# A change to a kernel

A Trainium2 kernel in Tile. Each change is traced through the code before it is run; then its result is given, and at the end why.

## The inputs

From the reference program:

~~~python
D_MODEL = 1024
BATCH = 1
SEQ = 512
DEPTH = 1
CHUNK = 64
N_LEFT_CHUNKS = 8
BAND = (N_LEFT_CHUNKS + 1) * CHUNK
ATT_HEADS = 8
ATT_HEAD_DIM = 64
D_ATT = ATT_HEADS * ATT_HEAD_DIM
D_CONV = D_MODEL // 2
CONV_WIDTH = 3
MAX_REL = 128
N_REL = 2 * MAX_REL + 1
EPS = 1e-6
NEG_BIG = -1e30
IN_SIZES = (D_ATT, D_ATT, D_ATT, D_ATT, D_CONV, D_CONV, D_CONV, D_CONV, D_MODEL, D_MODEL)
IN_COLS = sum(IN_SIZES)
IN_SPLITS = tuple(int(s) for s in np.cumsum(IN_SIZES)[:-1])
DEPTH_2 = 2
HEAD_DIM = 128
N_HEADS_A = 4
A_WIDTH = N_HEADS_A * HEAD_DIM
IDX_HEADS = 8
IDX_DIM = 64
IDX_TOPK_MAX = 256
N_HEADS_B = 4
GLA_DK = 64
GLA_DV = 128
GLA_GATE_RANK = 16
GLA_TAU = 16.0
B_WIDTH = N_HEADS_B * GLA_DV
N_HEADS_C = 8
C_WIDTH = N_HEADS_C * HEAD_DIM
SB_QBLOCK = 128
ROPE_THETA = 500000.0
ROPE_FRACTION = 4
D_FF = 4 * D_MODEL
N_EVEN = (DEPTH_2 + 1) // 2
N_ODD = DEPTH_2 // 2
AB_PROJ = sum(AB_SIZES)
_drawn_inputs = setup_inputs
def setup_inputs(seed=0):
    out = dict(first_inputs(seed))
    for name, value in second_inputs(seed + 1).items():
        if name != "x":
            out[name + "_2"] = value
    return out
def setup_inputs(seed=0):
    import zlib
    import numpy as np
    out = dict(_drawn_inputs(seed))
    spreads = {}
    factors = {'rel_bias': 4.642,
     'conv_b': 4.54,
     'gq_a_2': 8.0,
     'gk_a_2': 8.0,
     'b_gate_2': 2.978,
     'g_gla_2': 6.639,
     'gq_c_2': 8.0,
     'gk_c_2': 8.0}
    for name, (base, spread) in spreads.items():
        noise = np.random.default_rng([zlib.crc32(name.encode()), seed]).standard_normal(out[name].shape)
        drawn = base * np.exp(spread * noise) if base else spread * noise
        out[name] = __import__('jax').numpy.asarray(drawn.astype(out[name].dtype))
    for name, factor in factors.items():
        out[name] = (out[name] * factor).astype(out[name].dtype)
    return out
~~~

## The kernel

This version passes the check below. Parts that the changes do not touch are left out, as marked.

~~~python
from contextlib import ExitStack
import numpy as np
import concourse.bass as bass
import concourse.tile as tile
from concourse import mybir
from concourse.masks import make_identity
F32 = mybir.dt.float32
F32R = mybir.dt.float32r
U8 = mybir.dt.uint8
I32 = mybir.dt.int32
AF = mybir.ActivationFunctionType
ALU = mybir.AluOpType
AX = mybir.AxisListType
P = 128
T = 512
NT = T // P
D = 1024
KD = D // P
EPS = 1e-6
NEG = -1e30
RSQRT_MAGIC = float(0x5F3759DF)
# ... lines 22 to 43 stand in the diff
        def slot(name, dt=F32, tag="s"):
            return sp.tile([P, T], dt, tag=tag, bufs=SLOTS[tag], name=uid(name))
        def psum(name, tag="mm", shape=(P, T)):
            return pp.tile(list(shape), F32, tag=tag, bufs=BANKS[tag], name=uid(name))
        def tiny(name, n=16, tag="t16", bufs=24):
            return tp.tile([P, n], F32, tag=tag, bufs=bufs, name=uid(name))
        def first():
            return tc.high_priority(3000)
        def dump(name, tiles):
            if dbg is not None and name in dbg:
                for i, t_ in enumerate(tiles):
                    nc.sync.dma_start(dbg[name][i], t_)
        def heads(ap, n=4):
            return ap.rearrange("p (h d) -> p h d", h=n)
        xin = A["x"]
# ... lines 59 to 67 left out
        def col(name, i=0):
            o = CV[name][0] + i
            return vec[:, o:o + 1]
# ... lines 71 to 73 left out
        ident = cp.tile([P, P], F32, name="ident")
        make_identity(nc, ident)
        ones = cp.tile([P, 1], F32, name="ones")
        DVE.memset(ones, 1.0)
        ps = psum("warm", "acc")
# ... lines 79 to 87 left out
        DVE.tensor_tensor(gqk, col("gqc"), col("gkc"), op=ALU.mult)
# ... lines 89 to 101 left out
        def split(src, scale=None, tag="s", cols=slice(0, T)):
            hi = slot("hi", F32R, tag)
            lo = slot("lo", F32R, tag)
            if scale is None:
                ACT.activation(hi[:, cols], src[:, cols], AF.Copy)
                DVE.tensor_tensor(lo[:, cols], src[:, cols], hi[:, cols].bitcast(F32), op=ALU.subtract)
            else:
                ACT.activation(hi, src, AF.Copy, scale=scale)
                DVE.scalar_tensor_tensor(lo, src, scale, hi.bitcast(F32), op0=ALU.mult, op1=ALU.subtract)
            return hi, lo
        def scores(ps, q, k):
            PE.matmul(ps, q[0], k[0], start=True, stop=False)
            PE.matmul(ps, q[0], k[1], start=False, stop=False)
            PE.matmul(ps, q[1], k[0], start=False, stop=True)
        def split_w(raw, w, pieces=1):
            kd = raw.shape[1]
            hi = wp.tile([P, kd, w], F32R, tag="whi", bufs=3, name=uid("whi"))
            lo = wp.tile([P, kd, w], F32R, tag="wlo", bufs=3, name=uid("wlo"))
# ... lines 120 to 127 left out
            raw = wp.tile([P, kd, w], F32, tag="raw", bufs=2, name=uid("raw"))
# ... lines 129 to 135 left out
        def later(f):
            pending.append(f)
        def run_pending(last=None):
# ... lines 139 to 142 left out
            with first():
                if last is None:
                    for f in todo:
                        f()
                else:
                    with tc.issue_after(last.ins):
# ... lines 149 to 156 stand in the diff
                if ln[2] > 0:
                    continue
                with tc.issue_after(last.ins):
                    try:
                        n = next(ln[0])
                        ln[2] = ln[1] if n is None else n
                    except StopIteration:
                        lanes.remove(ln)
# ... lines 165 to 173 stand in the diff
                        lanes.remove(ln)
        def fm_tile(hi, lo, mt, xs, evac, i):
            kd = len(xs)
            ps = psum("fm")
            for k in range(kd):
                wh, wl = hi[:, k, mt:mt + P], lo[:, k, mt:mt + P]
                xh, xl = xs[k]
                PE.matmul(ps, wh, xh, start=k == 0, stop=False)
                PE.matmul(ps, wh, xl, start=False, stop=False)
                last = PE.matmul(ps, wl, xh, start=False, stop=k == kd - 1)
# ... lines 184 to 187 left out
        def proj_fm(W, r0, c0, ncols, xs, evac):
            kd = len(xs)
            w = 1024 // kd
            for ch in range(0, ncols, 2 * w):
                cw = min(2 * w, ncols - ch)
                raw = load_raw(kd, cw, (0, W[r0:r0 + kd * P, c0 + ch:c0 + ch + cw]))
                for hf in range(0, cw, w):
                    hi, lo = split_w(raw[:, :, hf:hf + w], w)
# ... lines 196 to 198 left out
        def proj_tok(W, r0, c0, xs, evac, tts=range(NT), pieces=1):
            kd = len(xs)
            pss = {tt: psum("tk") for tt in tts}
            for k0 in range(0, kd, 4):
                raw = load_raw(4, 512, (0, W[r0 + k0 * P:r0 + (k0 + 4) * P, c0:c0 + 512]), pieces=pieces)
                for k2 in range(0, 4, 2):
                    hi, lo = split_w(raw[:, k2:k2 + 2, :], 512, 2 if pieces > 1 and k0 + k2 == 0 else 1)
# ... lines 206 to 222 left out
        class SumSq:
# ... lines 224 to 226 left out
            def add(self, x, scale=1.0):
                if self.n == 0:
                    ACT.activation(self.acc, x, AF.Square, scale=scale)
                else:
                    sq = slot("sq", tag="sq")
# ... lines 232 to 240 left out
        def bcast(c4, name, tag="mm"):
# ... lines 242 to 244 left out
            t_ = slot(name)
# ... lines 246 to 252 left out
        def blk(t_, j):
            return t_[:, j * P:(j + 1) * P]
        def transpose_blocks(s, kmax, eng):
            ps = transposed([(kb, blk(s, kb)) for kb in range(kmax // P)])
            t_ = slot("pTs", tag="pTs")
# ... lines 258 to 265 left out
        def load_step(k):
            ps = transposed([(tt, blk(xblk[k], tt)) for tt in range(NT)], ("S0", "S1", "pT", "acc")[k % 4])
            t_ = "x" if k < 4 else "o"
            hi, lo = slot("hi", F32R, t_), slot("lo", F32R, t_)
# ... lines 270 to 274 left out
            with tc.issue_after(act.ins):
                if k == 0:
                    ACT.activation(sq0, xblk[k], AF.Square)
                else:
                    sq = slot("sq", tag="sq")
# ... lines 280 to 282 left out
        def norm_steps():
            for k in range(2, KD):
                load_x(k)
            for k in range(2, KD):
                with first():
                    load_step(k)
                yield
            s0 = tiny("s0", NT)
            DVE.reduce_sum(s0, heads(sq0), axis=AX.X)
            mean_rsqrt(r0, s0, NT, D)
            yield 16
            r0b = box["r0b"] = bcast(r0, "r0b", "acc")
            for k in range(KD):
                DVE.tensor_tensor(xf[k], xf[k], r0b, op=ALU.mult)
                xn[k] = split(xf[k], col("norm_g", k))
                yield 2
        W = A["w_in"]
        box = {}
        vtok = [None] * NT
# ... lines 302 to 314 stand in the diff
        gen = proj_tok(W, 0, 1024, xu, ev_v, pieces=4)
        with tc.issue_after(act[0].ins):
            next(gen)
        drain(gen)
        drain(proj_fm(W, 0, 0, 512, xu, ev_q))
        finish_lanes()
        drain(proj_fm(W, 0, 512, 512, xn, ev_k))
        with tc.issue_after(box["v"].ins):
            gab = cp.tile([P, 3 * P], F32, name="gab")
            nc.scalar.dma_start(gab, A["gab"])
            ropeA = cp.tile([P, NT, 2, 32], F32, name="ropeA")
# ... lines 326 to 337 stand in the diff
            bias = []
            for h2 in range(4):
                rv = slot("biasr", tag="g")
                for j in range(2):
                    h = 2 * h2 + j
                    nc.scalar.dma_start(rv[:, j * 256:(j + 1) * 256],
                                        bass.AP(tensor=rb.tensor, offset=rb.offset + h * NRB, ap=[[1, P], [1, 256]]))
                b = slot("bias", tag="go")
                DVE.tensor_copy(heads(b, 2), heads(rv, 2)[:, :, ::-1])
                for j in range(2):
                    DVE.memset(b[0:64, j * 256 + 192:(j + 1) * 256], NEG)
                    bias.append(b[:, j * 256:(j + 1) * 256])
        att = []
        def band_attention():
            units = [(tt, h) for tt in range(NT) for h in range(8)]
            st, pts, pa, sums = {}, {}, {}, {}
            for i in range(len(units) + 3):
                if i < len(units):
                    tt, h = units[i]
# ... lines 357 to 366 stand in the diff
                    DVE.tensor_tensor_reduce(out=s[:, kmax - near:kmax], in0=ps[:, kmax - near:kmax],
                                             in1=bias[h][:, 256 - near:], scale=1.0, scalar=-3e38,
                                             op0=ALU.add, op1=ALU.max, accum_out=m1)
                    nm = tiny("nm", 1)
                    if kmax > near:
                        m2 = tiny("m2", 1)
                        DVE.tensor_scalar(s[:, :kmax - near], ps[:, :kmax - near], col("rbc", h), -3e38,
# ... lines 374 to 377 left out
                    ACT.activation(s[:, :kmax], s[:, :kmax], AF.Exp, bias=nm, accum_out=sums[tt][:, h:h + 1])
                if 0 <= i - 2 < len(units):
                    pts[i - 2] = transpose_blocks(st.pop(i - 2), (units[i - 2][0] + 1) * P, ACT if i % 2 else DVE)
                if 0 <= i - 3:
                    tt, h = units[i - 3]
                    pT = pts.pop(i - 3)
                    if h == 0:
                        pa[tt] = psum("pa", "acc")
                    for kb in range(tt + 1):
                        PE.matmul(pa[tt][:, h * 64:(h + 1) * 64], blk(pT, kb), vtok[kb][:, h * 64:(h + 1) * 64],
                                  start=kb == 0, stop=kb == tt)
                    if h == 7:
                        rs = tp.tile([P, 8], F32, tag="sum8r", bufs=2, name=uid("rs"))
                        DVE.reciprocal(rs, sums[tt])
                        a = slot("att", tag="att")
                        DVE.tensor_tensor(heads(a, 8), heads(pa[tt], 8), rs[:, :, None].to_broadcast([P, 8, 64]),
                                          op=ALU.mult)
                        att.append(a)
                yield
        weave(band_attention(), 3, 2)
        gcs, vc = [None] * 4, [None] * 4
        def ev_gc(i, ps):
# ... lines 400 to 406 stand in the diff
            ACT.activation(a, cu[:, 2:], AF.Identity, scale=col("conv_w", 8 + i), bias=col("conv_b", i))
            DVE.scalar_tensor_tensor(a, cu[:, 1:T + 1], col("conv_w", 4 + i), a, op0=ALU.mult, op1=ALU.add)
            DVE.scalar_tensor_tensor(a, cu[:, 0:T], col("conv_w", i), a, op0=ALU.mult, op1=ALU.add)
            vc[i] = a
        def ev_gb(i, ps):
# ... lines 412 to 421 left out
        def ev_zc(i, ps):
            z = silu(ps)
            POOL.tensor_tensor(z, z, vc[i], op=ALU.mult)
# ... lines 425 to 438 left out
        for c in range(4):
# ... lines 440 to 450 left out
            drain(proj_fm(W, 0, 5120 + 256 * c, 256, xn, lambda i, ps, gv=gv: ev_ga(i, ps, gv, "isc")))
            drain(proj_fm(A["w_att_out"], 0, 256 * c, 256, atx, ev_ya))
            drain(proj_fm(A["w_conv_out"], 0, 256 * c, 256, cvx, ev_yc))
# ... lines 454 to 496 left out
        drain(proj_fm(A["w_out"], 0, 0, 1024, mx, ev_x1))
        W = A["w_in_ab"]
        ISQ = float(P) ** -0.5
        def rope(v, nh, tab, tt, half):
            vv = heads(v, nh)[:, :, 0:2 * half].rearrange("p h (a b) -> p h a b", a=2)
            cs = tab[:, tt, 0, :].rearrange("p (a b) -> p a b", a=2)[:, None, :, :].to_broadcast([P, nh, 2, half])
            sn = tab[:, tt, 1, :].rearrange("p (a b) -> p a b", a=2)[:, None, :, :].to_broadcast([P, nh, 2, half])
            t1 = tp.tile([P, nh, 2, half], F32, tag="rope", bufs=4, name=uid("rp"))
            t2 = tp.tile([P, nh, 2, half], F32, tag="rope", bufs=4, name=uid("rp"))
            POOL.tensor_tensor(t1, vv, cs, op=ALU.mult)
            POOL.tensor_tensor(t2, vv[:, :, ::-1, :], sn, op=ALU.mult)
            POOL.tensor_tensor(vv, t1, t2, op=ALU.add)
        def to_fm(tiles, tts, res, name, scale=1.0, tag="s", parts=False):
            lo, hi = min(tts) * P, (max(tts) + 1) * P
            for i in range(4):
                ps = transposed([(tt, blk(tiles[tt], i)) for tt in tts])
                if parts:
                    res[i] = split(ps, tag=tag, cols=slice(lo, hi))
                else:
                    res[i] = slot(name, tag=tag)
                    ACT.activation(res[i][:, lo:hi], ps[:, lo:hi], AF.Copy, scale=scale)
                yield
        iq, iqT = {}, [None] * 4
        def ev_iq(tt, ps):
            iq[tt] = slot("iq", tag="go")
# ... lines 522 to 528 stand in the diff
        smf = slot("smf", tag="isc")
        sm = slot("sm", tag="isc")
        smv = heads(sm)
        wab = cp.tile([P, NT, 8], F32, name="wab")
        wsg = cp.tile([P, NT, 8], F32, name="wsg")
        ik2 = slot("ik2", tag="isc")
        ikT = []
        def small1():
            ps = transposed([(tt, blk(smf, tt)) for tt in range(NT)])
            ACT.activation(sm, ps, AF.Copy)
            DVE.tensor_scalar(wsg, smv[:, :, 64:72], 0.0, 2.0, op0=ALU.is_ge, op1=ALU.mult)
            DVE.tensor_scalar(wsg, wsg, 1.0, None, op0=ALU.subtract)
            DVE.scalar_tensor_tensor(wab, smv[:, :, 64:72], 0.125 * 8.0 ** -0.5, wsg, op0=ALU.mult, op1=ALU.mult)
            for tt in range(NT):
                d = blk(ik2, tt)
                POOL.tensor_copy(d[:, 0:64], smv[:, tt, 0:64])
                rope(d[:, 0:64], 1, ropeI, tt, 8)
# ... lines 546 to 557 stand in the diff
                ACT.activation(ab, ab, AF.Ln, bias=1.0)
                mn = slot("mn", tag="g")
                DVE.tensor_scalar(mn, pg, col("b_gate", hp), 0.0, op0=ALU.add, op1=ALU.min)
                POOL.tensor_tensor(mn, mn, ab, op=ALU.subtract)
                b = slot("Bc")
                for tt in range(NT):
                    DVE.tensor_tensor_scan(blk(b, tt), ones.to_broadcast([P, P]), blk(mn, tt), 0.0, op0=ALU.mult, op1=ALU.add)
                Bc.append(b)
                yield
        def ev_small(i, ps):
            DVE.tensor_tensor(smf, ps, box["t0b"], op=ALU.mult)
            weave(small1(), 1, 4)
            weave(gates(), 3, 2)
        fm_tile(shi, slo, 0, nx, ev_small, 0)
        qb, kb_ = [None] * 2, [None] * 2
        def ev_qb(i, ps):
            qb[i] = slot("qb")
            DVE.scalar_tensor_tensor(qb[i], ps, 0.125, box["t0b"], op0=ALU.mult, op1=ALU.mult)
        def ev_kb(i, ps):
            kb_[i] = slot("kb")
            DVE.tensor_tensor(kb_[i], ps, box["t0b"], op=ALU.mult)
        drain(proj_fm(W, 0, 2120, 256, nx, ev_qb))
        drain(proj_fm(W, 0, 2376, 256, nx, ev_kb))
        n0 = cp.tile([P, P], F32, name="negm0")
        POOL.memset(n0, 0.0)
        POOL.memset(n0[0:64, 64:128], NEG)
        negm = [n0]
        SIDE = ("S0", "S1", "acc")
        def index_scores():
            n = 0
            for tt in (1, 2, 3):
                kmax = (tt + 1) * P
# ... lines 590 to 600 stand in the diff
                        DVE.tensor_scalar(acc[:, :kmax], rl[:, :kmax], wsg[:, tt, h:h + 1], None, op0=ALU.mult)
                    else:
                        DVE.scalar_tensor_tensor(acc[:, :kmax], rl[:, :kmax], wsg[:, tt, h:h + 1], acc[:, :kmax],
                                                 op0=ALU.mult, op1=ALU.add)
# ... lines 605 to 611 stand in the diff
                while len(negm) <= tt + (tt < 3):
                    yield
                acc = negm[tt]
                for r_ in range(16):
                    m8 = tp.tile([P, 8], F32, tag="m8", bufs=4, name=uid("m8"))
                    DVE.max(out=m8, in_=acc[:, :kmax])
                    DVE.match_replace(out=acc[:, :kmax], in_to_replace=m8, in_values=acc[:, :kmax], imm_value=-3e38)
                    yield
                DVE.tensor_scalar(acc[:, :kmax], acc[:, :kmax], -2e38, NEG, op0=ALU.is_gt, op1=ALU.mult)
        def tok_copy(scale, name, tag="s"):
            res = [None] * NT
            def ev(tt, ps):
# ... lines 624 to 630 stand in the diff
                raw_[tt] = slot(name, tag="go")
                ACT.activation(raw_[tt], ps, AF.Copy, scale=T0[:, tt:tt + 1])
                sq = slot("sq", tag="sq")
                ACT.activation(sq, raw_[tt], AF.Square)
                DVE.reduce_sum(ssq[:, tt, :], heads(sq), axis=AX.X)
                if tt < NT - 1:
                    return
                rs_ = cp.tile([P, NT * 4], F32, name=name + "_rs")
                mean_rsqrt(rs_, ssq.rearrange("p t h -> p (t h)"), NT * 4, P)
# ... lines 640 to 670 stand in the diff
            def upper(ap):
                return ap.rearrange("p b (g a m) -> p b g a m", a=2, m=m)[:, :, :, 1, :]
            bv = v4(Bc[hp])
            dl = slot("dl", tag="g")
            dv = v4(dl)
            ref = bv[:, :, 0, m - 1:m]
            POOL.tensor_tensor(dv, bv, ref[:, :, :, None].to_broadcast([P, T // (2 * m), 2, m]), op=ALU.subtract)
            ACT.activation(dv[:, :, 1, :], dv[:, :, 1, :], AF.Exp, scale=1.0 / 16)
            ACT.activation(dv[:, :, 0, :], dv[:, :, 0, :], AF.Exp, scale=-1.0 / 16)
            POOL.tensor_tensor(dv[:, :, 0, :], dv[:, :, 0, :], v4(kb_[hp])[:, :, 0, :], op=ALU.mult)
            for j in range(2):
                r = slice(j * 64, (j + 1) * 64)
                (DVE if j else POOL).tensor_tensor(yz[r, :, j, :].rearrange("p b (g m) -> p b g m", m=m), upper(heads(dl)[r]),
                                   upper(heads(qb[hp])[r]), op=ALU.mult)
            yield
            ps = gram_bank()
            pv = ps.rearrange("p b (j t) -> p b j t", j=2)
            for b in range(NT):
                PE.matmul(ps[:, b, :], blk(dl, b), yz[:, b, :, :], start=True, stop=True)
# ... lines 690 to 696 stand in the diff
                    for o in range(0, P, 2 * m):
                        ACT.activation(g_[o:o + m, :, o + m:o + 2 * m], pv[o:o + m, :, j, o // 2:o // 2 + m], AF.Copy)
# ... lines 699 to 705 stand in the diff
            for i in range(2):
                next(todo[i])
            for hp in range(2):
                yield from diagonal(hp)
            for i, lv in enumerate(todo):
                drain(lv)
                if i + 2 < len(todo):
# ... lines 713 to 729 stand in the diff
                bl = heads(Bc[hp])
                tot = bl[:, :, P - 1:P]
                et = tp.tile([P, NT, 1], F32, tag="et", bufs=2, name=uid("et"))
                ACT.activation(et, tot, AF.Exp, scale=1.0 / 16)
                ets.append(et)
                ke = slot("ke", tag="g")
                kev = heads(ke)
                POOL.tensor_tensor(kev, tot.to_broadcast([P, NT, P]), bl, op=ALU.subtract)
                ACT.activation(ke, ke, AF.Exp, scale=1.0 / 16)
                POOL.tensor_tensor(ke, ke, kb_[hp], op=ALU.mult)
                yield 8
                ps = transposed([(b, blk(ke, b)) for b in range(NT - 1)])
                kt = slot("keT", tag="go")
                ACT.activation(kt[:, 0:3 * P], ps[:, 0:3 * P], AF.Copy)
                kes.append(kt)
                yield
# ... lines 746 to 763 left out
        def attend():
            units = [(h, tt) for h in range(4) for tt in range(NT)]
            st, pts, po = {}, {}, {}
            for i in range(len(units) + 3):
                if i < len(units):
                    h, tt = units[i]
                    kmax = (tt + 1) * P
                    ps = psum("S", f"S{i % 2}")
                    PE.matmul(ps[:, :kmax], blk(qaT[h], tt), kaT[h][:, :kmax], start=True, stop=True)
                    s = st[i] = slot("S", tag="Ss")
                    m1 = tiny("m1", 1)
                    DVE.tensor_tensor_reduce(out=s[:, :kmax], in0=ps[:, :kmax], in1=negm[tt][:, :kmax], scale=1.0,
                                             scalar=-3e38, op0=ALU.add, op1=ALU.max, accum_out=m1)
                    nm = tiny("nm", 1)
                    DVE.tensor_scalar(nm, m1, -1.0, None, op0=ALU.mult)
                    sm_ = tiny("sum", 1)
                    ACT.activation(s[:, :kmax], s[:, :kmax], AF.Exp, bias=nm, accum_out=sm_)
                    rc = tiny("rc", 1)
                    DVE.reciprocal(rc, sm_)
                    DVE.tensor_scalar(s[:, :kmax], s[:, :kmax], rc, None, op0=ALU.mult)
                if 0 <= i - 2 < len(units):
                    pts[i - 2] = transpose_blocks(st.pop(i - 2), (units[i - 2][1] + 1) * P, ACT)
                if 0 <= i - 3:
                    h, tt = units[i - 3]
                    pT = pts.pop(i - 3)
                    if tt == 0:
                        po[h] = psum("oa", "acc")
                    for kb in range(tt + 1):
                        PE.matmul(blk(po[h], tt), blk(va[kb], h), blk(pT, kb), start=kb == 0, stop=kb == tt)
                    if tt == NT - 1:
                        oax.append(split(po[h], tag="o"))
                yield
        weave(decayed(), 1, 2)
        vb, ev = tok_copy(T0, "vb")
# ... lines 798 to 805 stand in the diff
        def ev_og(tt, ps):
            a = slot("og", tag="g")
            ACT.activation(a, ps, AF.Copy, scale=T0[:, tt:tt + 1])
            g_ = slot("ogs")
            ACT.activation(g_, a, AF.Sigmoid)
            POOL.tensor_tensor(g_, g_, a, op=ALU.mult)
            POOL.tensor_tensor(heads(g_), heads(g_), gab[:, None, 2 * P:3 * P].to_broadcast([P, 4, P]), op=ALU.mult)
            gs[tt] = g_
        drain(proj_tok(W, 0, 3160, nx, ev_og))
        finish_lanes()
        dump("oa", [x_[0].bitcast(F32) for x_ in oax])
        obx = []
        def decay_out():
            pos, ob = [], []
            so, ro = tiny("so", 16), tiny("ro", 16)
            for tt in range(NT):
                po = psum("ob", ("S0", "S1", "acc", "pT")[tt])
                pos.append(po)
                for hp in range(2):
                    if tt:
                        PE.matmul(po[:, 2 * hp * P:(2 * hp + 2) * P], blk(qes[hp], tt), states[hp][tt], start=True,
                                  stop=False)
                    for h in (2 * hp, 2 * hp + 1):
                        PE.matmul(blk(po, h), gatt[h][:, tt, :], blk(vb[tt], h), start=tt == 0,
                                  stop=tt == 0 or h % 2 == 1)
                sq = slot("sq", tag="sq")
                ACT.activation(sq, po, AF.Square)
                DVE.reduce_sum(so[:, tt * 4:(tt + 1) * 4], heads(sq), axis=AX.X)
                yield
            mean_rsqrt(ro, so, 16, P)
            for tt in (3, 0, 1, 2):
                o_ = slot("ob")
                for h in range(4):
                    DVE.scalar_tensor_tensor(blk(o_, h), blk(pos[tt], h), ro[:, tt * 4 + h:tt * 4 + h + 1],
                                             blk(gs[tt], h), op0=ALU.mult, op1=ALU.mult)
# ... lines 841 to 847 stand in the diff
        def residual(x, ss, gname, nxt, done):
            def ev(i, ps):
                DVE.tensor_tensor(x[i], ps, x[i], op=ALU.add)
                nxt[i] = split(x[i], col(gname, i))
                ss.add(x[i])
# ... lines 853 to 859 left out
        def scale_of(ss, dst, after=None):
# ... lines 861 to 873 left out
        drain(proj_fm(A["w_out_ab"], 0, 0, 1024, oax, add_to(x)))
        ss3 = SumSq()
        drain(proj_fm(A["w_out_ab"], 512, 0, 1024, obx, residual(x, ss3, "gn0", nx3, scale_of(ss3, T3, mk_bcast(T3, "t3b")))))
# ... lines 877 to 894 left out
        for g in range(4):
# ... lines 896 to 898 left out
            drain(proj_fm(A["w_down0"], g * 1024, 0, 1024, hid,
# ... lines 900 to 902 left out
        W = A["w_in_c"]
# ... lines 904 to 911 left out
        def c_side(grp, c0, is_q):
            nm_ = "cq" if is_q else "ck"
            raw_, res = [None] * NT, [None] * 4
            ssq = cp.tile([P, NT, 4], F32, name=uid(nm_ + "ss"))
            rr = []
            def ev(tt, ps):
                raw_[tt] = slot(nm_, tag="go")
                ACT.activation(raw_[tt], ps, AF.Copy)
                sq = slot("sq", tag="sq")
# ... lines 921 to 930 left out
            drain(proj_tok(W, 0, c0, nx4, ev))
            return res, rr
        def stick_breaking(cq, ck, vcv, rq):
            rn = cp.tile([P, NT, 4], F32, name=uid("rn"))
# ... lines 935 to 937 left out
            for i in range(len(units) + 3):
                if i < len(units):
                    h, tt = units[i]
                    kmax = (tt + 1) * P
                    ps = psum("S", f"S{i % 2}")
                    PE.matmul(ps[:, :kmax], blk(cq[h], tt), ck[h][:, :kmax], start=True, stop=True)
                    sg = st[i] = slot("sgp", tag="Ss")
                    sn = slot("sgn", tag="isc")
                    ACT.activation(sn[:, :kmax], ps[:, :kmax], AF.Sigmoid, scale=rn[:, tt, h:h + 1])
                    ACT.activation(sg[:, :kmax], ps[:, :kmax], AF.Sigmoid, scale=rq[:, tt, h:h + 1])
                    dg = slice(kmax - P, kmax)
                    POOL.affine_select(out=sn[:, dg], in_=sn[:, dg], pattern=[[-1, P]], compare_op=ALU.is_gt, fill=1.0,
# ... lines 950 to 956 stand in the diff
                    DVE.tensor_tensor(sg[:, :kmax], sg[:, :kmax], R[:, 1:kmax + 1], op=ALU.mult)
                if 0 <= i - 2 < len(units):
                    ats[i - 2] = transpose_blocks(st.pop(i - 2), (units[i - 2][1] + 1) * P, ACT if i % 2 else DVE)
                if 0 <= i - 3:
                    h, tt = units[i - 3]
                    aT = ats.pop(i - 3)
                    if tt == 0:
                        po[h] = psum("oc", "acc")
                    for kb in range(tt + 1):
                        PE.matmul(blk(po[h], tt), blk(vcv[kb], h), blk(aT, kb), start=kb == 0, stop=kb == tt)
                    if tt == NT - 1:
                        ocx.append(split(po[h], tag="o" if len(ocx) < 4 else "s"))
                yield (3 if i < 3 else None)
        def c_group(grp):
            vcv, ev = tok_copy(T4, "vcv", "s" if grp else "att")
            ck, _ = c_side(grp, 1024 + 512 * grp, False)
            cq, rq = c_side(grp, 512 * grp, True)
            gen = proj_tok(W, 0, 2048 + 512 * grp, nx4, ev)
# ... lines 975 to 978 left out
            drain(gen)
# ... lines 980 to 983 left out
        drain(proj_fm(A["w_out_c"], 0, 0, 1024, ocx[:4], add_to(x)))
        drain(proj_fm(A["w_out_c"], 512, 0, 1024, ocx[4:6], add_to(x)))
        finish_lanes()
        ss5 = SumSq()
        drain(proj_fm(A["w_out_c"], 768, 0, 1024, ocx[6:],
# ... lines 989 to 991 left out
        for g in range(4):
            hid = mlp_up(A["w_up1"], g, nx5, "t5b")
            if g == 0:
                for tt in range(NT):
                    row = []
                    for hf in range(2):
                        ps = transposed([(j, blk(x[hf * 4 + j], tt)) for j in range(4)])
                        t_ = slot("xo", tag="go" if hf else "att")
                        ACT.activation(t_, ps, AF.Copy)
                        row.append(t_)
                    xo.append(row)
            for hf in range(2):
# ... lines 1004 to 1007 left out
                drain(proj_tok(A["w_down1"], g * 1024, hf * 512, hid, ev_o))
def host_arrays(inp):
    a = {n: np.ascontiguousarray(np.asarray(v)) for n, v in inp.items()}
    A = {"x": a["x"][0], "w_in": a["w_in"][0], "w_att_out": a["w_att_out"][0], "w_conv_out": a["w_conv_out"][0],
         "w_out": a["w_out"][0], "w_in_ab": a["w_in_ab_2"][0], "w_gate_up": a["w_gate_up_2"][0],
         "w_out_ab": a["w_out_ab_2"][0], "w_in_c": a["w_in_c_2"][0], "w_out_c": a["w_out_c_2"][0],
         "w_up0": a["w_up_2"][0], "w_up1": a["w_up_2"][1], "w_down0": a["w_down_2"][0], "w_down1": a["w_down_2"][1]}
    def c(v):
        return np.asarray(v).reshape(-1, P).T
# ... lines 1017 to 1022 stand in the diff
    rel = np.clip(np.arange(383) - 127, -128, 128) + 128
    A["rb_ext"] = a["rel_bias"][0][:, rel]
    pos = np.arange(T, dtype=np.float32)
    def rope(rot):
        half = rot // 2
        inv = np.power(np.float32(500000.0), -np.arange(half, dtype=np.float32) * np.float32(2.0) / np.float32(rot))
        ang = (pos[:, None] * inv[None, :].astype(np.float32)).astype(np.float32)
        cs, sn = np.cos(ang), np.sin(ang)
        r = np.stack([np.concatenate([cs, cs], 1), np.concatenate([-sn, sn], 1)], 1)
        return r.reshape(NT, P, 2, rot).transpose(1, 0, 2, 3).astype(np.float32)
# ... lines 1033 to 1039 stand in the diff
    return {n: np.ascontiguousarray(v) for n, v in A.items()}
def kernel(**inputs):
# ... lines 1042 to 1048 stand in the diff
    with tile.TileContext(nc) as tc:
        body(tc, A, out)
    r = run_bass_kernel_spmd(nc, [{f"in_{n}": a for n, a in arrays.items()}], core_ids=[0])
    return r.results[0]["out_0"].reshape(1, T, D)
~~~

## The check

Each version is built for the chip and then run in the instruction-level simulator with its race detector on. The run must end, and the outputs must be finite and agree with the reference within bounds. A version can fail by a data race, a semaphore race, a deadlock, NaN or inf, wrong values, a read of memory that it has not written, or a refusal by the build. The simulator fills memory that was never written with NaN and refuses most reads of bytes that still belong to an earlier tile. Tile gives a tile its slot at its first write; tiles of one tag take their slots in the order in which the code first writes them, while other ready work may be reordered; a deadlock over slots is found when the kernel is built.

## Change 1, to the kernel above

~~~diff
--- before.py
+++ after.py
@@ -22,22 +22,27 @@
 CV = {}
 _o = 0
 for _n, _w in (("norm_g", 8), ("gf", 8), ("gm0", 8), ("gm1", 8), ("gn0", 8), ("gn1", 8),
-               ("conv_w", 12), ("conv_b", 4), ("b_gate", 2), ("gqc", 1), ("gkc", 1), ("rbc", 8)):
+               ("conv_w", 12), ("conv_b", 4), ("b_gate", 2), ("gqc", 1), ("gkc", 1), ("rbc", 8), ("gqr", 1),
+               ("gkr", 1)):
     CV[_n] = (_o, _w)
     _o += _w
 NCV = _o
-SLOTS = {"s": 35, "x": 8, "o": 8, "att": 4, "isc": 3, "go": 6, "Ss": 4, "pTs": 2, "g": 4, "sq": 2}
+SLOTS = {"s": 39, "x": 8, "o": 8, "att": 4, "isc": 3, "go": 6, "Ss": 4, "pTs": 2, "g": 4, "sq": 2}
+FILL = 480
 BANKS = {"mm": 4, "S0": 1, "S1": 1, "pT": 1, "acc": 1}
 def body(tc, A, out, dbg=None):
     nc = tc.nc
     ACT, DVE, PE, POOL = nc.scalar, nc.vector, nc.tensor, nc.gpsimd
     with ExitStack() as es:
+        fp = es.enter_context(tc.tile_pool(name="fill", bufs=1))
+        wp = es.enter_context(tc.tile_pool(name="w", bufs=1))
+        sp = es.enter_context(tc.tile_pool(name="slots", bufs=1))
         cp = es.enter_context(tc.tile_pool(name="const", bufs=1))
-        sp = es.enter_context(tc.tile_pool(name="slots", bufs=1))
         tp = es.enter_context(tc.tile_pool(name="tiny", bufs=1))
-        wp = es.enter_context(tc.tile_pool(name="w", bufs=1))
         pp = es.enter_context(tc.tile_pool(name="ps", bufs=1, space=bass.MemoryType.PSUM))
         cnt = [0]
+        fill = fp.tile([P, FILL], F32, name="fill")
+        nc.gpsimd.memset(fill[:, 0:1], 0.0)
         def uid(s):
             cnt[0] += 1
             return f"{s}_{cnt[0]}"
@@ -149,8 +154,8 @@
                         for f in todo:
                             f()
         lanes = []
-        def weave(gen, every=1, delay=1):
-            lanes.append([gen, every, delay])
+        def weave(gen, every=1, delay=1, name=""):
+            lanes.append([gen, every, delay, name])
         def tick(last):
             for ln in lanes[:]:
                 ln[2] -= 1
@@ -165,9 +170,12 @@
         def drain(gen):
             for _ in gen:
                 pass
-        def finish_lanes():
-            while lanes:
-                for ln in lanes[:]:
+        def finish_lanes(name=None):
+            while True:
+                left = [ln for ln in lanes if name in (None, ln[3])]
+                if not left:
+                    return
+                for ln in left:
                     try:
                         next(ln[0])
                     except StopIteration:
@@ -302,13 +310,18 @@
         def ev_v(tt, ps):
             vtok[tt] = slot("vtok")
             box["v"] = ACT.activation(vtok[tt], ps, AF.Copy, scale=r0[:, tt:tt + 1])
-        qT, kT = [None] * 4, [None] * 4
+        qT, kz = [None] * 4, [None] * 8
+        def pad_rows(t_, j):
+            POOL.memset(t_[64 - 64 * j:128 - 64 * j, :], 0.0)
         def ev_q(i, ps):
             qT[i] = slot("qT")
             DVE.scalar_tensor_tensor(qT[i], ps, 0.125, box["r0b"], op0=ALU.mult, op1=ALU.mult)
         def ev_k(i, ps):
-            kT[i] = slot("kT")
-            ACT.activation(kT[i], ps, AF.Copy)
+            for j in range(2):
+                t_ = kz[2 * i + j] = slot("kz")
+                r = slice(64 * j, 64 * j + 64)
+                pad_rows(t_, j)
+                ACT.activation(t_[r, :], ps[r, :], AF.Copy)
         with first():
             act = [load_step(0), load_step(1)]
         weave(norm_steps(), 3, 2)
@@ -326,12 +339,13 @@
             nc.scalar.dma_start(ropeA, A["ropeA"])
             ropeI = cp.tile([P, NT, 2, 16], F32, name="ropeI")
             nc.scalar.dma_start(ropeI, A["ropeI"])
-            gmask = cp.tile([P, 6, P], U8, name="gmask")
-            for i in range(2):
+            gmask = cp.tile([P, 5, P], U8, name="gmask")
+            for i, n_ in ((0, 3), (3, 2)):
                 gmf = slot("gmf", tag="g")
-                nc.scalar.dma_start(gmf[:, 0:3 * P], A["gmask"][:, 3 * i:3 * i + 3, :])
-                POOL.tensor_copy(gmask[:, 3 * i:3 * i + 3, :], gmf[:, 0:3 * P].rearrange("p (m s) -> p m s", m=3))
+                nc.scalar.dma_start(gmf[:, 0:n_ * P], A["gmask"][:, i:i + n_, :])
+                POOL.tensor_copy(gmask[:, i:i + n_, :], gmf[:, 0:n_ * P].rearrange("p (m s) -> p m s", m=n_))
             wgu = cp.tile([P, 256], F32, name="wgu")
+            POOL.memset(wgu, 0.0)
             nc.scalar.dma_start(wgu[96:112, :], A["w_gate_up"])
             rb = A["rb_ext"]
             NRB = rb.shape[1]
@@ -357,10 +371,8 @@
                     kmax = (tt + 1) * P
                     if h == 0:
                         sums[tt] = tp.tile([P, 8], F32, tag="sum8", bufs=2, name=uid("sums"))
-                    hp, hh = h // 2, (h % 2) * 64
                     ps = psum("S", f"S{h % 2}")
-                    PE.matmul(ps[:, :kmax], blk(qT[hp], tt)[hh:hh + 64, :], kT[hp][hh:hh + 64, :kmax],
-                              start=True, stop=True)
+                    PE.matmul(ps[:, :kmax], blk(qT[h // 2], tt), kz[h][:, :kmax], start=True, stop=True)
                     near = min(kmax, 256)
                     s = st[i] = slot("S", tag="Ss")
                     m1 = tiny("m1", 1)
@@ -400,7 +412,7 @@
             gcs[i] = slot("gc")
             ACT.activation(gcs[i], ps, AF.Copy)
         def ev_u(i, ps):
-            cu = sp.tile([P, T + 2], F32, tag="R", bufs=2, name=uid("cu"))
+            cu = tp.tile([P, T + 2], F32, tag="R", bufs=2, name=uid("cu"))
             DVE.memset(cu[:, 0:2], 0.0)
             DVE.tensor_tensor(cu[:, 2:], ps, gcs[i], op=ALU.mult)
             a = gcs[i]
@@ -522,7 +534,7 @@
             ACT.activation(iq[tt], ps, AF.Copy, scale=T0[:, tt:tt + 1])
             rope(iq[tt], 8, ropeI, tt, 8)
             if tt == NT - 1:
-                weave(to_fm(iq, (1, 2, 3), iqT, "iqT", tag="o", parts=True), 2, 6)
+                weave(to_fm(iq, (1, 2, 3), iqT, "iqT", tag="o", parts=True), 2, 12)
         drain(proj_tok(W, 0, 1536, nx, ev_iq, tts=(1, 2, 3)))
         raw = load_raw(KD, P, (0, W[:, 2048:2176]), (96, W[:, 3144:3160]))
         shi, slo = split_w(raw, P)
@@ -546,12 +558,19 @@
                 POOL.tensor_copy(d[:, 64:128], d[:, 0:64])
             yield 17
             ps = transposed([(tt, blk(ik2, tt)) for tt in range(NT)])
-            ikT.extend(split(ps))
+            for j in range(2):
+                hi, lo = slot("hi", F32R), slot("lo", F32R)
+                r = slice(64 * j, 64 * j + 64)
+                pad_rows(hi.bitcast(F32), j)
+                pad_rows(lo.bitcast(F32), j)
+                ACT.activation(hi[r, :], ps[r, :], AF.Copy)
+                DVE.tensor_tensor(lo[r, :], ps[r, :], hi[r, :].bitcast(F32), op=ALU.subtract)
+                ikT.append((hi, lo))
         Bc = []
         def gates():
             for hp in range(2):
                 pg = psum("pg", "S1")
-                PE.matmul(pg, blk(wgu, hp)[96:112, :], smf[96:112, :], start=True, stop=True)
+                PE.matmul(pg, blk(wgu, hp), smf, start=True, stop=True)
                 ab = slot("ab", tag="g")
                 ACT.activation(ab, pg, AF.Abs, bias=col("b_gate", hp))
                 ACT.activation(ab, ab, AF.Exp, scale=-1.0)
@@ -590,11 +609,9 @@
                 acc = slot("isc", tag="isc")
                 negm.append(acc)
                 for h in range(8):
-                    hp, hh = h // 2, (h % 2) * 64
                     ps = psum("is", SIDE[n % 3])
                     n += 1
-                    scores(ps[:, :kmax], [blk(q_, tt)[hh:hh + 64, :] for q_ in iqT[hp]],
-                           [k_[hh:hh + 64, :kmax] for k_ in ikT])
+                    scores(ps[:, :kmax], [blk(q_, tt) for q_ in iqT[h // 2]], [k_[:, :kmax] for k_ in ikT[h % 2]])
                     rl = slot("rl", tag="Ss")
                     ACT.activation(rl[:, :kmax], ps[:, :kmax], AF.Relu, scale=wab[:, tt, h:h + 1])
                     if h == 0:
@@ -605,7 +622,7 @@
                     yield
                 POOL.memset(acc[0:64, kmax - 64:kmax], -1e38)
                 if tt == 1:
-                    weave(best_keys(), 2, 2)
+                    weave(best_keys(), 2, 2, "keys")
         def best_keys():
             for tt in (1, 2, 3):
                 kmax = (tt + 1) * P
@@ -624,7 +641,15 @@
                 res[tt] = slot(name, tag=tag)
                 ACT.activation(res[tt], ps, AF.Copy, scale=scale[:, tt:tt + 1])
             return res, ev
-        def qk_side(c0, gofs, post, name):
+        def gained(gofs, name):
+            t_ = cp.tile([P, NT, 2, 32], F32, name=name)
+            g_ = gab[:, gofs:gofs + 32]
+            POOL.tensor_tensor(t_[:, :, 0, :], ropeA[:, :, 0, :], g_[:, None, :].to_broadcast([P, NT, 32]), op=ALU.mult)
+            for j in range(2):
+                POOL.tensor_tensor(t_[:, :, 1, 16 * j:16 * j + 16], ropeA[:, :, 1, 16 * j:16 * j + 16],
+                                   g_[:, None, 16 - 16 * j:32 - 16 * j].to_broadcast([P, NT, 16]), op=ALU.mult)
+            return t_
+        def qk_side(c0, tab, gcol, post, name):
             raw_, res = [None] * NT, [None] * NT
             ssq = cp.tile([P, NT, 4], F32, name=name + "_ss")
             def ev(tt, ps):
@@ -640,31 +665,34 @@
                 if post != 1.0:
                     DVE.tensor_scalar(rs_, rs_, post, None, op0=ALU.mult)
                 for t2 in range(NT):
-                    for h in range(4):
-                        v = blk(raw_[t2], h)
-                        DVE.scalar_tensor_tensor(v, v, rs_[:, t2 * 4 + h:t2 * 4 + h + 1], gab[:, gofs:gofs + P],
-                                                 op0=ALU.mult, op1=ALU.mult)
-                    rope(raw_[t2], 4, ropeA, t2, 16)
-                weave(to_fm(raw_, range(NT), res, name + "T"), 3, 24)
+                    v = heads(raw_[t2])
+                    DVE.tensor_tensor(v, v, rs_[:, t2 * 4:t2 * 4 + 4, None].to_broadcast([P, 4, P]), op=ALU.mult)
+                    rope(raw_[t2], 4, tab, t2, 16)
+                weave(to_fm(raw_, range(NT), res, name + "T", gcol), 3, 24, "qk")
             drain(proj_tok(W, 0, c0, nx, ev))
             return res
-        gatt = []
-        for h in range(4):
-            g_ = slot("gatt", tag="att")
-            POOL.memset(g_, 0.0)
-            gatt.append(heads(g_))
+        gatt = [heads(slot("gatt", tag="att")) for _ in range(4)]
+        hsel = cp.tile([P, 2], F32, name="hsel")
+        POOL.memset(hsel, 0.0)
+        POOL.memset(hsel[0:64, 0:1], 1.0)
+        POOL.memset(hsel[64:128, 1:2], 1.0)
         ngr = [0]
         def gram_bank():
             ngr[0] += 1
-            return psum("gr", SIDE[ngr[0] % 3], (P, NT, P))
+            return psum("gr", SIDE[ngr[0] % 2], (P, NT, P))
         def diagonal(hp):
+            own = slot("own", tag="g")
+            POOL.tensor_tensor(own, kb_[hp], qb[hp], op=ALU.mult)
+            yield
+            ps = gram_bank()
+            for b in range(NT):
+                PE.matmul(ps[:, b, 0:2], blk(own, b), hsel, start=True, stop=True)
+            dsb = tp.tile([P, NT, 2], F32, tag="dsb", bufs=2, name=uid("dsb"))
+            DVE.tensor_copy(dsb, ps[:, :, 0:2])
             for j in range(2):
-                ps = gram_bank()
                 for b in range(NT):
-                    PE.matmul(ps[:, b, :], blk(kb_[hp], b)[j * 64:(j + 1) * 64, :], blk(qb[hp], b)[j * 64:(j + 1) * 64, :],
-                              start=True, stop=True)
-                DVE.copy_predicated(gatt[2 * hp + j], gmask[:, 0, :][:, None, :].to_broadcast([P, NT, P]), ps)
-                yield
+                    ACT.activation(gatt[2 * hp + j][:, b, :], ident, AF.Copy, scale=dsb[:, b, j:j + 1])
+            yield
         def level(hp, li, m, yz):
             def v4(t_):
                 return t_.rearrange("p (g a m) -> p g a m", a=2, m=m)
@@ -690,7 +718,7 @@
             for j in range(2):
                 g_ = gatt[2 * hp + j]
                 if m <= 16:
-                    msk = upper(gmask[:, li + 1:li + 2, :])
+                    msk = upper(gmask[:, li:li + 1, :])
                     DVE.copy_predicated(upper(g_), msk.to_broadcast([P, NT, 64 // m, m]),
                                         pv[:, :, j, :].rearrange("p b (g m) -> p b g m", m=m))
                 else:
@@ -699,7 +727,7 @@
         def grams():
             yzs = []
             for i in range(2):
-                t_ = slot("yz", tag="pTs")
+                t_ = slot("yz")
                 POOL.memset(t_, 0.0)
                 yzs.append(t_.rearrange("p (b j t) -> p b j t", b=NT, j=2))
             todo = [level(hp, li, m, yzs[hp]) for li, m in enumerate((1, 2, 4, 8, 16, 32, 64)) for hp in range(2)]
@@ -713,17 +741,16 @@
                     next(todo[i + 2])
                 yield
         weave(index_scores(), 1, 9)
-        weave(grams(), 5, 18)
-        kaT = qk_side(512, P, 1.0, "ka")
-        qaT = qk_side(0, 0, ISQ, "qa")
+        kaT = qk_side(512, gained(P, "ropeK"), col("gkr"), 1.0, "ka")
+        qaT = qk_side(0, gained(0, "ropeQ"), col("gqr"), ISQ, "qa")
+        weave(grams(), 5, 3, "grams")
         va, ev = tok_copy(T0, "va")
         drain(proj_tok(W, 0, 1024, nx, ev))
-        finish_lanes()
         qes, kes, states = [], [], [[None] * NT for _ in range(2)]
         ets = []
         def decayed():
             for hp in range(2):
-                qe = slot("qe", tag="g")
+                qe = slot("qe")
                 ACT.activation(qe, Bc[hp], AF.Exp, scale=1.0 / 16)
                 POOL.tensor_tensor(qe, qe, qb[hp], op=ALU.mult)
                 qes.append(qe)
@@ -798,8 +825,9 @@
         gen = proj_tok(W, 0, 2632, nx, ev)
         for _ in range(3):
             next(gen)
-        finish_lanes()
-        weave(attend(), 3, 1)
+        finish_lanes("keys")
+        finish_lanes("qk")
+        weave(attend(), 2, 1)
         drain(gen)
         weave(sum_states(), 4, 2)
         gs = [None] * NT
@@ -841,7 +869,7 @@
                 ob.append(o_)
             ob = ob[1:] + ob[:1]
             dump("ob", ob)
-            yield 16
+            yield 19
             for i in range(4):
                 obx.append(split(transposed([(tt, blk(ob[tt], i)) for tt in range(NT)])))
                 yield 2
@@ -950,7 +978,7 @@
                                        base=0, channel_multiplier=1)
                     POOL.affine_select(out=sg[:, dg], in_=sg[:, dg], pattern=[[-1, P]], compare_op=ALU.is_gt, fill=0.0,
                                        base=0, channel_multiplier=1)
-                    R = sp.tile([P, T + 2], F32, tag="R", bufs=2, name=uid("R"))
+                    R = tp.tile([P, T + 2], F32, tag="R", bufs=2, name=uid("R"))
                     POOL.memset(R[:, kmax:kmax + 1], 1.0)
                     DVE.tensor_tensor_scan(R[:, 0:kmax][:, ::-1], sn[:, :kmax][:, ::-1], zero.to_broadcast([P, kmax]), 1.0,
                                            op0=ALU.mult, op1=ALU.add)
@@ -1017,6 +1045,8 @@
     parts = [c(a["norm_g"][0]), c(a["final_norm_g"]), c(a["g_mix_2"][0]), c(a["g_mix_2"][1]), c(a["g_ffn_2"][0]),
              c(a["g_ffn_2"][1]), c(a["conv_w"][0]), c(a["conv_b"][0]), c(a["b_gate_2"][0]), c(a["gq_c_2"][0]),
              c(a["gk_c_2"][0]), np.broadcast_to(a["rel_bias"][0][:, 256][None, :], (P, 8))]
+    for n_ in ("gq_a_2", "gk_a_2"):
+        parts.append(np.concatenate([np.ones(32, np.float32), a[n_][0][32:]])[:, None])
     A["vec"] = np.concatenate(parts, axis=1)
     rows = np.concatenate([a["gq_a_2"][0], a["gk_a_2"][0], a["g_gla_2"][0]])
     A["gab"] = np.broadcast_to(rows[None, :], (P, 3 * P))
@@ -1033,7 +1063,7 @@
     A["ropeA"] = rope(32)
     A["ropeI"] = rope(16)
     s, t = np.arange(P)[:, None], np.arange(P)[None, :]
-    ms = [s == t]
+    ms = []
     for m in (1, 2, 4, 8, 16):
         ms.append((s // (2 * m) == t // (2 * m)) & (s % (2 * m) < m) & (t % (2 * m) >= m))
     A["gmask"] = np.stack(ms, 1).astype(np.float32)
@@ -1042,7 +1072,7 @@
     import concourse.bacc as bacc
     from concourse.bass_utils import run_bass_kernel_spmd
     arrays = host_arrays(inputs)
-    nc = bacc.Bacc("TRN2", target_bir_lowering=False, num_devices=1)
+    nc = bacc.Bacc("TRN2", target_bir_lowering=False, num_devices=1, dynamic_dma_scratch_size=2048)
     A = {n: nc.dram_tensor(f"in_{n}", a.shape, mybir.dt.from_np(a.dtype), kind="ExternalInput").ap()
          for n, a in arrays.items()}
     out = nc.dram_tensor("out_0", (T, D), F32, kind="ExternalOutput").ap()
~~~

### Trace

1. Hunks in order.
- CV gains gqr and gkr, one column each; "s" goes 35 to 39; a new pool "fill" of 480 fp32; pools reordered.
- weave takes a name, finish_lanes a name filter.
- kT[4] becomes kz[8], rows outside the head zeroed. gmask 6 to 5 planes. wgu zeroed first.
- Band scores contract over 128 rows. The R/cu tag moves from sp to tp.
- The iqT lane delay goes 6 to 12. ikT becomes two zero-padded (hi, lo) pairs. The gate matmul uses all 128 rows.
- index_scores uses full rows; best_keys is named "keys".
- gained() folds q/k gains into rope tables; the remaining gains go through gcol; these lanes are named "qk".
- gatt is no longer memset; diagonal uses hsel, "own" (tag g) and dsb. gram_bank uses S0/S1 only. Mask index li+1 becomes li. yz moves pTs to s, qe g to s.
- grams starts after qaT; one full finish_lanes goes; before attend only "keys" and "qk" are finished. attend every 2. decay_out yields 19.
- Host: two vec parts, one mask fewer. DMA scratch 2048.

2. vec columns. The old widths sum to 48+12+4+2+1+1+8 = 76, then gqr at 76, gkr at 77. The host appends, after the rbc part, gq_a then gk_a, each [128,1]. The order matches. The vec load is left out.

3. pad_rows. j=0 clears t_[64:128], j=1 clears t_[0:64]; the copies write r = 0:64 and 64:128. Together all 128 rows are covered. Head h uses qT[h//2] and kz[h]; kz[2i+j] holds rows 64j.. of tile i, so h=5 takes kz[5], i=2, j=1. The other head's q rows meet zeros. Starts at 0 and 64 are quadrant starts. Closed.

4. ikT. small1 writes the key into d[:,0:64] and copies it to d[:,64:128], so ps rows 0:64 and 64:128 both hold it. ikT[j] keeps half j; h reads ikT[h % 2] with iqT[h//2]. Values hold. One doubt: hi and lo are F32R tiles whose padding comes through `hi.bitcast(F32)`. Zero is exact in any rounding; whether the builder wants an F32R producer is something the Trainium skill does not say.

5. Gate matmul. wgu is memset whole, then rows 96:112 are loaded by DMA; both writes touch one tile, which Tile orders. smf's 128 rows come from `(0, W[:, 2048:2176])`, 128 columns, with 96:112 replaced. All rows are finite, so zero weights add zero. `blk(wgu, hp)` is [128,128]. Closed.

6. gained. Old output for i<16: v_i g_i cos − v_{i+16} g_{i+16} sin. The new table plane 1, j=0, multiplies by g_[16:32]; j=1 by g_[0:16]. This matches the swap in `vv[:, :, ::-1, :]`. For dims 32:127 the gain is gcol, ones in 0:32. to_fm's fifth parameter is scale, so gcol scales per partition; after the transpose the partition is the head dim. ssq is taken on the raw values as before. Correct.

7. diagonal. Output [s,j] = sum over d of own[d,s]·hsel[d,j], with own = kb·qb. hsel column 0 selects 0:64, column 1 selects 64:128. gatt[2hp+j][:, b, :] = ident·dsb, which writes every column of every block, zeros off the diagonal. Is anything written to gatt earlier? grams calls only next(todo[0..1]), which stop at the first yield after yz; the copy into g_ comes in drain(lv), after both diagonals. Closed. dsb copies ps[:, :, 0:2], exactly what the four matmuls write. Each starts with start=True, clearing bits but not data (Trainium skill, PSUM page), and none accumulates.

8. Masks. The host list now begins with m=1 at index 0; level uses li, with li=0 at m=1 and li=4 at m=16. The loads cover 0:3 and 3:5. Closed.

9. finish_lanes("keys"). best_keys spins on `while len(negm) <= tt + (tt < 3): yield`; if index_scores were unfinished, the named loop would never end. index_scores has 24 yields, every tick after 9, about 33 ticks. The tick sites are left out, but lane lengths (35 band steps at every 3, the delay of 24) fit about 32 ticks a projection. Three projections pass before the call, so negm has 4 entries long before. finish_lanes("qk") covers both to_fm lanes before attend indexes qaT and kaT. gatt is read by decay_out only after the full finish_lanes().

10. PSUM tags with grams beside attend. attend holds "acc" across four units; gram_bank now takes SIDE[0..1] = S0, S1. Each gram bank is filled and read inside one step, as are attend's S banks. No hold crosses. Good.

11. Tag g, 4 slots: two dl live, one ke across its yield 8, one og inside ev_og. "own" adds a third beside two dl, in the first four grams steps (delay 3, every 5: before tick about 23 of the va projection), before decayed. Together these are at most 4.

12. Tag s, 39 slots. Near the vb evacuation, assuming nx sits in s like residual's split: nx 16, qb/kb_/Bc 6, ka/qa/va 12, yz 2, qe 2 = 38, then vb wants 4. grams (19 steps at every 5) still holds Bc then. attend, run every 2 over the rest of vb, releases kaT[0] and qaT[0] after four units. That is tight: about 3 free against 4, unless attend moves further. The nx tag, the yields of proj_tok and the tick places are left out, so no deadlock can be shown. In the first layer kz adds 4 and SLOTS adds 4, which balances.

13. Space. Slots: 80 × 2 KiB = 160 KiB, +8 from before; fill 1.9 KiB; rope tables 2 KiB; the rest is small: about +12 KiB. The scratch falls from the 16 KiB carveout to 2 KiB if the argument counts bytes per partition, which gives 14 KiB back. It fits by growth; the full sum cannot be formed from the printed lines.

14. R/cu in tp: same tag, two buffers, same [P,T+2] shape. The fill tile is written in one column and never read. yz is memset whole before partial writes. The iqT delay: 12+8 ticks against roughly 40 before index_scores starts. Closed.

15. Weighing. Algebra, masks, indices and initial writes all hold. The riskiest new access is the unmemset gatt, closed by `ACT.activation(gatt[2 * hp + j][:, b, :], ident, ...)` running before any drain(lv). The remaining risk is a slot deadlock in s around vb, then a builder objection to the bitcast memset. Neither is established by printed lines; a pass is forecast.

Verdict before the run: it passes the check (chance of passing: 72 in 100).

### Result

The version passed the check. It also gave the right result on a Trainium2 chip.

## Why change 1 passed

A near version deadlocked:

~~~text
DeadlockException: Deadlock detected!
Tile R_1755_8764 (needed by I-8765, InstMemset from kernel.py::982) is waiting for a slot of tag 'R' of pool 'tiny' (bufs=2); all of that tag's slots are held by R_1747_8718, R_1751_8741.
Tile pTs_1049_4948 (needed by I-4949, InstActivation from kernel.py::267) is waiting for a slot of tag 'pTs' of pool 'slots' (bufs=2); all of that tag's slots are held by yz_938_4397, yz_939_4399.
Tile tr_1058_4982 (needed by I-4983, InstMatmult from kernel.py::259) is waiting for a slot of tag 'pT' of pool 'ps' (bufs=1); all of that tag's slots are held by tr_1048_4946.
[cut]
~~~

From that version to this one:

~~~diff
--- before.py
+++ after.py
@@ -728,5 +728,5 @@
             yzs = []
             for i in range(2):
-                t_ = slot("yz", tag="pTs")
+                t_ = slot("yz")
                 POOL.memset(t_, 0.0)
                 yzs.append(t_.rearrange("p (b j t) -> p b j t", b=NT, j=2))
~~~

The easiest place to break was the lifetime of the two `yz` tiles. The old kernel ran a full `finish_lanes()` after the `va` projection, so `grams` was over before `attend`. That protected `slot("yz", tag="pTs")`, although pTs has 2 slots.

The change starts `grams` later, drops that call, and before `attend` finishes only "keys" and "qk". `grams` needs 19 resumptions at every 5, so it can still run while `attend` allocates in `transpose_blocks` with `slot("pTs", tag="pTs")`. `t_ = slot("yz")` takes the pair from "s" (39 slots) and leaves both pTs slots to `attend`.

The near version shows the failure. pTs_1049_4948 waits for a slot while yz_938_4397 and yz_939_4399 hold both. tr_1058_4982 waits for the one pT bank, held by tr_1048_4946, likely the transpose that pTs_1049 should copy out. The remaining `level` steps, which must use `yz` before its release, are written later and are likely held up, directly or not, by these waits. The R_1755 line is likely downstream of the same stall.

The deciding rule, that a tile keeps its slot until its last use and tiles of one tag are taken in written order, comes from the message and the stated check. The build finds it, so no program of the near version reaches a chip.

The trace in hindsight. The forecast was right, but its reasons only partly cover the real risk. Step 1 records "yz moves pTs to s", yet no later step counts tag pTs, where `attend` needs slots that a live `yz` pair would hold. Step 10 checked the overlap of `grams` and `attend` only for PSUM, and step 12 counted `yz` only as a load on "s". Step 15 named the gatt writes as the riskiest access instead.

Step 9 overstates one case. `best_keys` waits only on `len(negm)`, and the fourth entry is appended at the start of the tt = 3 scores, so with `index_scores` unfinished inside tt = 3 the named loop would end and read partial scores rather than spin. Steps 9, 12 and 14 rested on left-out tick places, and step 12 also on an assumed tag for `nx`. The pass settles the open doubts in the build and simulator: the bitcast memset is accepted, the space fits, and "s" with 39 slots does not deadlock.

To carry over. When a change removes a full lane finish so that one generator overlaps another, list every tag whose slots the first holds across yields and check whether the second allocates from it.
